# A change to a kernel

A Trainium2 kernel in Tile. Each change is traced through the code before it is run; then its result is given, and at the end why.

## The inputs

From the reference program:

~~~python
D_MODEL = 1024
BATCH = 1
SEQ = 128
DEPTH = 2
DEC_BATCH = 1
DEC_SEQ = 256
PAST_LEN = 128
GRID_W = 64
D_FF = 2816
S5_WIDTH = 512
S5_GROUP = 16
S5_GROUPS = S5_WIDTH // S5_GROUP
S5_STATE = 64
CONV_WIDTH = 256
CONV_K = 31
SG_WIDTH = 256
SG_CHUNK = 128
SG_HEADS = 4
SG_HEAD_DIM = SG_WIDTH // SG_HEADS
N_BRANCH = 3
IN_COLS = S5_WIDTH + 2 * CONV_WIDTH + 2 * SG_WIDTH
N_MOD = 9
EPS = 1e-6
kernel_name = 'hybrid_s5_conv_sgmlp_diffusion_step'
_first_inputs = setup_inputs
_narrow_inputs = setup_inputs
~~~

The reference program's inputs, by name, type and shape:

~~~text
x_prompt: float32 [1, 128, 1024]
x_sample: float32 [1, 256, 1024]
state_ssm: float32 [1, 2, 2, 32, 64, 2]
c: float32 [1, 1024]
c_ctx: float32 [1024]
w_mod: float32 [2, 1024, 9216]
b_mod: float32 [2, 9216]
norm_g: float32 [2, 3, 1024]
ffn_w1: float32 [2, 2, 1024, 5632]
ffn_w2: float32 [2, 2, 2816, 1024]
w_in: float32 [2, 1024, 1536]
w_gate: float32 [2, 1024, 3072]
b_gate: float32 [2, 3072]
s5_a_re: float32 [2, 2, 32, 64]
s5_a_im: float32 [2, 2, 32, 64]
s5_log_dt: float32 [2, 2, 32]
s5_b_re: float32 [2, 2, 32, 64, 16]
s5_b_im: float32 [2, 2, 32, 64, 16]
s5_c_re: float32 [2, 2, 32, 16, 64]
s5_c_im: float32 [2, 2, 32, 16, 64]
s5_d: float32 [2, 512]
s5_w_glu: float32 [2, 512, 512]
w_br_a: float32 [2, 512, 1024]
conv_w: float32 [2, 31, 256]
conv_b: float32 [2, 256]
conv_ln_g: float32 [2, 256]
conv_ln_b: float32 [2, 256]
w_br_b: float32 [2, 256, 1024]
sg_ln_g: float32 [2, 256]
sg_ln_b: float32 [2, 256]
sg_w: float32 [2, 4, 128, 128]
sg_b: float32 [2, 4, 128]
w_br_c: float32 [2, 256, 1024]
w_out: float32 [2, 1024, 1024]
final_g: float32 [1024]
~~~

## The kernel

This version passes the check below. Parts that the changes do not touch are left out, as marked.

~~~python
import math
from collections import deque
from functools import partial
from contextlib import ExitStack, nullcontext
import concourse.bass as bass
import concourse.tile as tile
from concourse import mybir
from concourse._compat import with_exitstack
from concourse.masks import make_identity
F32 = mybir.dt.float32
F32R = mybir.dt.float32r
I32 = mybir.dt.int32
AF = mybir.ActivationFunctionType
ALU = mybir.AluOpType
PSUM = bass.MemoryType.PSUM
DRAM = bass.MemoryType.DRAM
P = 128
DEPTH = 2
D = 1024
KD = D // P
NCTX = 128
NLAT = 256
NT = NCTX + NLAT
NX = NT + 2
SEGS = ((0, 0, NCTX), (1, NCTX, NT))
GRID_W = 64
DFF = 2816
FT = DFF // P
CHUNKS = ((0, 8), (8, 16), (16, 22))
NMOD = 9
EPS = 1e-6
G = 32
H = 16
PS = 64
TC = 8
CC = NCTX // TC
CL = NLAT // TC
NCH = CC + CL
EC = CC + 1
EL = CL + 1
NE = EC + EL
CONV_K = 31
PADW = CONV_K // 2
CW = NT + 3 * PADW
CO = CW - 2 * PADW
WU = 1024
MG = 2048
TWO_PI = 2.0 * math.pi
GELU_A = 0.044715
GELU_S = 2.0 * math.sqrt(2.0 / math.pi)
@with_exitstack
def hybrid_step(ctx: ExitStack, tc: tile.TileContext, I, pos_r, pos_c, y_prompt, y_sample, new_state):
    nc = tc.nc
    act, dve, pool, pe = nc.scalar, nc.vector, nc.gpsimd, nc.tensor
    ctx.enter_context(tc.manual_schedule(engines={mybir.EngineType.PE}))
    cst = ctx.enter_context(tc.tile_pool(name="cst", bufs=1))
    wrp = ctx.enter_context(tc.tile_pool(name="wrp", bufs=3))
    whp = ctx.enter_context(tc.tile_pool(name="whp", bufs=3))
    hp = ctx.enter_context(tc.tile_pool(name="hp", bufs=1))
    ap_ = ctx.enter_context(tc.tile_pool(name="ap", bufs=8))
    tp = ctx.enter_context(tc.tile_pool(name="tp", bufs=2))
    mx = ctx.enter_context(tc.tile_pool(name="mx", bufs=1))
    sp = ctx.enter_context(tc.tile_pool(name="sp", bufs=1))
    ps_mm = ctx.enter_context(tc.tile_pool(name="ps_mm", bufs=4, space=PSUM))
    ps_ax = ctx.enter_context(tc.tile_pool(name="ps_ax", bufs=2, space=PSUM))
    ps_tb = ctx.enter_context(tc.tile_pool(name="ps_tb", bufs=2, space=PSUM))
    drm = ctx.enter_context(tc.tile_pool(name="drm", bufs=1, space=DRAM))
    def mm_bank():
        return ps_mm.tile([P, 512], F32, tag="mm", name="mm")
    def ax_bank():
        return ps_ax.tile([P, 512], F32, tag="ax", name="ax")
    def tb_bank():
        return ps_tb.tile([P, 512], F32, tag="tb", name="tb")
    def tmp(name, n=NT):
        if n <= 16:
            return tp.tile([P, n], F32, tag="tiny", name=name, bufs=8)
        return tp.tile([P, n], F32, tag="t", name=name, bufs=11)
    def c4(shape, name):
        return sp.tile(shape, F32, tag="c4", name=name, bufs=5)
    def c3(shape, name):
        return sp.tile(shape, F32, tag="c3", name=name, bufs=5)
    def c2(shape, name):
        return sp.tile(shape, F32, tag="c2", name=name, bufs=7)
    def m6(shape, name, dt=F32):
        return mx.tile(shape, dt, tag="m6", name=name, bufs=4)
    def s1(shape, name):
        return sp.tile(shape, F32, tag="s1", name=name, bufs=7)
    def tt(out, a, b, op, eng=None):
        (eng or dve).tensor_tensor(out, a, b, op=op)
    def mul(out, a, b, eng=None):
        tt(out, a, b, ALU.mult, eng)
    def add(out, a, b, eng=None):
        tt(out, a, b, ALU.add, eng)
    def sub(out, a, b, eng=None):
        tt(out, a, b, ALU.subtract, eng)
    def ts_(out, a, s1, s2=None, op0=ALU.mult, op1=None):
        if s2 is None:
            dve.tensor_scalar(out, a, s1, None, op0=op0)
        else:
            dve.tensor_scalar(out, a, s1, s2, op0=op0, op1=op1)
    def stt(out, a, s, b, op0=ALU.mult, op1=ALU.add):
        dve.scalar_tensor_tensor(out, a, s, b, op0=op0, op1=op1)
    def split(full, hi, lo):
        act.activation(hi, full, AF.Copy)
        sub(lo, full, hi.bitcast(F32))
    ident = cst.tile([P, P], F32, tag="ident", name="ident")
    make_identity(nc, ident)
    ones = cst.tile([P, P], F32, tag="ones", name="ones")
    pool.memset(ones, 1.0)
    eps_t = cst.tile([P, 1], F32, tag="eps", name="eps_t")
    pool.memset(eps_t, EPS)
    def transpose(out, in_, rows):
        pe.transpose(out, in_, ident[:rows, :rows])
    early = {"on": True}
    def ahead():
        return nullcontext() if early["on"] else tc.high_priority()
    def wraw(src, kt, ncol):
        raw = wrp.tile([P, WU], F32, tag="wr", name="wr")
        with ahead():
            nc.sync.dma_start(
                raw[:, : kt * ncol].rearrange("p (k c) -> p k c", c=ncol),
                src.rearrange("(k p) c -> p k c", p=P),
            )
        return raw
    def emit_unit(src):
        kt, ncol = src.shape[0] // P, src.shape[1]
        raw = wraw(src, kt, ncol)
        n = kt * ncol
        hi = whp.tile([P, WU], F32R, tag="wh", name="wh")
        lo = whp.tile([P, WU], F32R, tag="wl", name="wl")
        with ahead():
            split(raw[:, :n], hi[:, :n], lo[:, :n])
        return (
            hi[:, :n].rearrange("p (k c) -> p k c", c=ncol),
            lo[:, :n].rearrange("p (k c) -> p k c", c=ncol),
        )
    LOOK = 2
# ... lines 138 to 140 left out
    def prefetch(i):
        while len(ready) <= min(i, len(seq) - 1):
            ready.append(emit_unit(seq[len(ready)]))
    def next_unit(src):
        i = state["i"]
        state["i"] = i + 1
        assert str(seq[i]) == str(src), (i, seq[i], src)
        prefetch(i + LOOK)
        u = ready[i]
        ready[i] = None
        return u
    def proj_srcs(srcs):
        n = srcs[0].shape[0] // P
        return [s[k0 * P : k1 * P, :] for k0, k1 in kparts(n) for s in srcs]
    def mm3(out, w, x, k, cols, first, last):
        wh, wl = w
        xh, xl = x
        pe.matmul(out, wh[:, k, cols], xh, start=first, stop=False)
        pe.matmul(out, wh[:, k, cols], xl, start=False, stop=False)
        pe.matmul(out, wl[:, k, cols], xh, start=False, stop=last)
        for _ in range(3):
            if small:
                small.popleft()()
    small = deque()
    def flush():
        while small:
            small.popleft()()
    def mcols(m):
        return slice(m * P, (m + 1) * P)
    tracks = []
    def track(gen, rate, start=0):
        tracks.append([gen, rate, -start * rate])
    def tick():
        flush()
        for t in list(tracks):
            t[2] += t[1]
            while t[2] >= 1.0:
                t[2] -= 1.0
                try:
                    next(t[0])
                except StopIteration:
                    tracks.remove(t)
                    break
    def drain():
        for t in tracks:
            for _ in t[0]:
                pass
        tracks.clear()
    def kparts(n):
        return [(k, min(k + 4, n)) for k in range(0, n, 4)]
# ... lines 191 to 206 left out
    x = [cst.tile([P, NT], F32, tag=f"x{k}", name=f"x{k}") for k in range(KD)]
    tok = {}
    def load_tokens():
        posr = tmp("posr", 4 * (NLAT // GRID_W)).rearrange("p (k r) -> p k r", k=4)
        posc = tmp("posc", 4 * GRID_W).rearrange("p (k c) -> p k c", k=4)
        raws = []
        for t in range(3):
            raw = c4([P, D], "xraw")
            src = I["x_prompt"][0] if t == 0 else I["x_sample"][0, (t - 1) * P : t * P, :]
            nc.sync.dma_start(raw, src)
            raws.append(raw)
        nc.scalar.dma_start(posr, pos_r)
        nc.scalar.dma_start(posc, pos_c)
        tok["x"] = raws, posr, posc
    def tokens(k):
# ... lines 222 to 229 left out
        if k < 4:
            pv = posr[:, k, :].unsqueeze(2).to_broadcast([P, nr, GRID_W])
        else:
            pv = posc[:, k - 4, :].unsqueeze(1).to_broadcast([P, nr, GRID_W])
        add(xv, bv, pv)
    pv_t = []
# ... lines 236 to 257 left out
    def load_vectors(l, rows, rows2):
        b = ax_bank()
        transpose(b[:, :P], rows, P)
        pv = cst.tile([P, P], F32, tag=f"pv{l}", name=f"pv{l}")
        act.activation(pv, b[:, :P], AF.Copy)
        pv_t.append(pv)
        b = ax_bank()
        transpose(b[:, :76], rows2, 76)
        bm = cst.tile([P, 76], F32, tag=f"bm{l}", name=f"bm{l}")
        act.activation(bm, b[:, :76], AF.Copy)
        bm_t.append(bm)
    def svec(l, i):
        return bm_t[l][:, 72 + i : 73 + i]
    silu_c = cst.tile([P, KD, 32], F32, tag="silu_c", name="silu_c")
    def cond_rows():
        pool.memset(silu_c, 0.0)
        crow = tmp("crow", P)[:16, :]
        nc.scalar.dma_start(crow[0:8, :], I["c_ctx"].rearrange("(k p) -> k p", p=P))
        nc.scalar.dma_start(crow[8:16, :], I["c"][0].rearrange("(k p) -> k p", p=P))
        return crow
    def load_cond(crow):
        b = ax_bank()
        transpose(b[:, :16], crow, 16)
        for s in range(2):
            act.activation(silu_c[:, :, s], b[:, 8 * s : 8 * s + 8], AF.Silu)
    mod_t = [cst.tile([P, 72, 2], F32, tag=f"mod{l}", name=f"mod{l}") for l in range(DEPTH)]
    sc_t = [[cst.tile([P, KD, 2], F32, tag=f"sc{l}{i}", name=f"sc{l}{i}") for i in range(3)] for l in range(DEPTH)]
    gt_t = [[cst.tile([P, KD, 2], F32, tag=f"gt{l}{i}", name=f"gt{l}{i}") for i in range(3)] for l in range(DEPTH)]
    def mod_group(l, q):
# ... lines 287 to 297 left out
        def load(k):
            raws = []
            for src in parts:
                raw = c4([P, WU], "modw") if half and k > 3 else m6([P, WU], "modw")
                dst = raw.rearrange("p (a c) -> p a c", a=2) if half else raw
                with ahead():
                    nc.sync.dma_start(dst, src[k * P : (k + 1) * P])
                raws.append(raw)
            return raws
        if half:
# ... lines 308 to 323 left out
        ev = sp.tile([P, 512], F32, tag="c2", name="modev", bufs=7)
# ... lines 325 to 330 left out
        for s, c0 in enumerate(starts):
            j0 = c0 // P
            bias = bm_t[l][:, j0 : j0 + nb].unsqueeze(2).to_broadcast([P, nb, 2])
            add(mod_t[l][:, j0 : j0 + nb, :], src[:, :, s, 0:2], bias)
    pick = cst.tile([P, 2, 32], F32, tag="pick", name="pick")
    pool.memset(pick, 0.0)
    for s_ in range(2):
        pool.memset(pick[:, s_, s_ : s_ + 1], 1.0)
    def mod_wide(l, c0, n=WU):
        acc = [c4([P, WU], f"macc{s}") for s in range(2)]
        for k in range(KD):
            raw = m6([P, WU], "modw")
            nc.sync.dma_start(raw, I["w_mod"][l][k * P : (k + 1) * P, c0 : c0 + WU])
            for s in range(2):
                if k == 0:
                    act.activation(acc[s], raw, AF.Copy, scale=silu_c[:, k, s : s + 1])
                else:
                    stt(acc[s], raw, silu_c[:, k, s : s + 1], acc[s])
                yield
        w = WU // 4
# ... lines 351 to 364 left out
    def mod_out(l, b, starts, w):
        nb = w // P
        ev = sp.tile([P, 512], F32, tag="c2", name="modev", bufs=7)
        act.activation(ev[:, :w], b[:, :w], AF.Copy)
        b2 = ax_bank()
        for j in range(nb):
            transpose(b2[:, j * P : (j + 1) * P], ev[:, j * P : (j + 1) * P], P)
        src = b2[:, :w].rearrange("p (b s r) -> p b s r", s=4, r=32)
        for s, c0 in enumerate(starts):
            j0 = c0 // P
            bias = bm_t[l][:, j0 : j0 + nb].unsqueeze(2).to_broadcast([P, nb, 2])
            add(mod_t[l][:, j0 : j0 + nb, :], src[:, :, s, 0:2], bias)
    def mod_vec(l, i):
        return mod_t[l][:, 8 * i : 8 * i + 8, :]
    def norm_scale(l, i, k0=0, k1=KD):
        g = pv_t[l][:, 8 * i + k0 : 8 * i + k1].unsqueeze(2).to_broadcast([P, k1 - k0, 2])
        stt(sc_t[l][i][:, k0:k1, :], mod_vec(l, 3 * i + 1)[:, k0:k1, :], 1.0, g, op0=ALU.add, op1=ALU.mult)
    def gate_scale(l, i):
        ts_(gt_t[l][i], mod_vec(l, 3 * i + 2), 1.0 if i == 1 else 0.5)
    class Stats:
        def __init__(self):
            self.acc = None
            self.std = tmp("std", 4)
            self.loaded = False
        def on(self, m):
            sq = tmp("sq")
            act.activation(sq, x[m], AF.Square)
            if m == 0:
                self.acc = sq
            elif m < KD - 1:
                nacc = tmp("sqacc") if m == 1 else self.acc
                add(nacc, self.acc, sq)
                self.acc = nacc
            else:
                self.last = sq
            if m == 4 and not self.loaded:
                self.preload(sq)
        def preload(self, t):
            act.activation(self.std[:, 3:4], t[:, 0:1], AF.Sqrt, bias=eps_t)
            self.loaded = True
        def finish(self, b):
            cs = [slice(t * P, (t + 1) * P) for t in range(3)]
            for t in range(3):
                pe.matmul(b[:, t : t + 1], self.acc[:, cs[t]], ones[:, 0:1], start=True, stop=False)
                pe.matmul(b[:, t : t + 1], self.last[:, cs[t]], ones[:, 0:1], start=False, stop=True)
            act.activation(self.std[:, :3], b[:, :3], AF.Sqrt, bias=eps_t, scale=1.0 / D)
            self.rstd = tmp("rstd", 4)
            dve.reciprocal(self.rstd, self.std)
    def diag_rows(cols):
        dg = tmp("diag")
        for t in range(3):
            ts_(dg[:, t * P : (t + 1) * P], ident, cols[:, t : t + 1])
        return dg
    def bcast_diag(dg):
        b = ax_bank()
        pe.matmul(b[:, :NT], ones, dg, start=True, stop=True)
        return b
    def warm(n):
        b = tb_bank()
        for _ in range(n):
            pe.matmul(b[:, :P], ident, ident, start=True, stop=True)
    class Lead:
        def __init__(self, l, i):
            self.sh = mod_vec(l, 3 * i)
            self.sc = sc_t[l][i]
            self.st = Stats()
            self.xs = []
            self.hs = []
        def raw(self):
            k = len(self.xs)
            hi = ap_.tile([P, NX], F32R, tag="ah", name="xh")
            lo = ap_.tile([P, NX], F32R, tag="al", name="xl")
            dve.tensor_copy(hi[:, NT:], self.sh[:, k, :])
            sub(lo[:, NT:], self.sh[:, k, :], hi[:, NT:].bitcast(F32))
            for s, a, e in SEGS:
                act.activation(hi[:, a:e], x[k][:, a:e], AF.Copy, scale=self.sc[:, k, s : s + 1])
                stt(
                    lo[:, a:e], x[k][:, a:e], self.sc[:, k, s : s + 1], hi[:, a:e].bitcast(F32),
                    op0=ALU.mult, op1=ALU.subtract,
                )
            self.xs.append((hi, lo))
        def steps(self):
# ... lines 447 to 454 left out
            for k in range(KD):
# ... lines 456 to 458 left out
                hi = hp.tile([P, NT], F32R, tag=f"hh{k}", name=f"hh{k}")
                lo = hp.tile([P, NT], F32R, tag=f"hl{k}", name=f"hl{k}")
                mul(t, x[k], rb)
                for s, a, e in SEGS:
                    sc, sh = self.sc[:, k, s : s + 1], self.sh[:, k, s : s + 1]
                    if k % 2:
                        ts_(t[:, a:e], t[:, a:e], sc, sh, op0=ALU.mult, op1=ALU.add)
                    else:
                        act.activation(t[:, a:e], t[:, a:e], AF.Identity, scale=sc, bias=sh)
                split(t, hi, lo)
                self.hs.append((hi, lo))
            yield
        def start(self):
            track(self.steps(), 1.0)
        def proj(self, src):
            return proj([src], self.xs, NX, True)
        def result(self, b):
            t = tmp("ld")
            s = tmp("lds", 2)
            with tc.high_priority():
                mul(t, b[:, :NT], self.rb)
                act.activation(s, b[:, NT:NX], AF.Copy)
            return t, s
    KW = 0
    class First:
        def __init__(self):
            self.st = Stats()
            self.hs = []
        def root(self):
            self.st.finish(ax_bank())
            self.dg = diag_rows(self.st.rstd)
        def bcast(self):
            self.rb = bcast_diag(self.dg)
            self.xr = []
        def scale(self, k0):
            for k in range(k0, k0 + 4):
                t = ap_.tile([P, NX], F32, tag="al", name="xr")[:, :NT]
                mul(t, self.rb[:, :NT], x[k])
                self.xr.append(t)
        def half(self, k0, then=None):
            sh, sc = mod_vec(0, 0), sc_t[0][0]
            def low(k):
                hi, lo = self.hs[k]
                sub(lo, self.xr[k], hi.bitcast(F32))
            for k in range(k0, k0 + 4):
                t = self.xr[k]
                hi = hp.tile([P, NT], F32R, tag=f"hh{k}", name=f"hh{k}")
                lo = hp.tile([P, NT], F32R, tag=f"hl{k}", name=f"hl{k}")
                for s, a, e in SEGS:
                    ts_(t[:, a:e], t[:, a:e], sc[:, k, s : s + 1], sh[:, k, s : s + 1], op0=ALU.mult, op1=ALU.add)
                act.activation(hi, t, AF.Copy)
                self.hs.append((hi, lo))
# ... lines 511 to 515 left out
    def residual(l, i, m, b):
        for s, a, e in SEGS:
            stt(x[m][:, a:e], b[:, a:e], gt_t[l][i][:, m, s : s + 1], x[m][:, a:e])
    def a_pair():
        hi = ap_.tile([P, NX], F32R, tag="ah", name="ah")
        lo = ap_.tile([P, NX], F32R, tag="al", name="al")
        return hi[:, :NT], lo[:, :NT]
    def ffn_srcs(l, j):
        w1 = I["ffn_w1"][l, j]
        w2 = I["ffn_w2"][l, j]
        for c0, c1 in CHUNKS:
            for f in range(c0, c1, 2):
                gu = [w1[:, f * P : (f + 2) * P], w1[:, DFF + f * P : DFF + (f + 2) * P]]
                if f == 0 and (l, j) == (0, 0):
                    yield from proj_srcs(gu)
                else:
                    for s in gu:
                        yield from proj_srcs([s])
            for n in range(4):
                yield from proj_srcs([w2[c0 * P : c1 * P, n * 2 * P : (n + 1) * 2 * P]])
    def ffn(l, j, i, ld, nxt, more=None):
        w1 = I["ffn_w1"][l, j]
        w2 = I["ffn_w2"][l, j]
        lead = 0 if more else 4
        if lead:
            ld.start()
        for ci, (c0, c1) in enumerate(CHUNKS):
            acts = []
            for f in range(c0, c1, 2):
                gu = [w1[:, f * P : (f + 2) * P], w1[:, DFF + f * P : DFF + (f + 2) * P]]
                sg = []
                av = []
                if f == 0 and more:
                    bg, bu = proj(gu, ld.hs, NT, True, more)
                else:
                    bg = ld.proj(gu[0]) if f < lead else proj([gu[0]], ld.hs)
                    bu = None
                for m in range(2):
                    if f < lead:
                        t, sh = ld.result(bg[m])
                        for s, a, e in SEGS:
                            act.activation(t[:, a:e], t[:, a:e], AF.Silu, bias=sh[:, s : s + 1])
                    else:
                        t = tmp("sg")
                        act.activation(t, bg[m][:, :NT], AF.Silu)
                    sg.append(t)
                if bu is None:
                    bu = ld.proj(gu[1]) if f == 0 else proj([gu[1]], ld.hs, kfirst=f == 2)
                for m in range(2):
                    if f < lead - 2:
                        t, sh = ld.result(bu[m])
                        for s, a, e in SEGS:
                            stt(t[:, a:e], t[:, a:e], sh[:, s : s + 1], sg[m][:, a:e], op0=ALU.add, op1=ALU.mult)
                    else:
                        t = tmp("av")
                        mul(t, bu[m][:, :NT], sg[m])
                    av.append(t)
                for m in range(2):
                    hl = a_pair()
                    split(av[m], *hl)
                    acts.append(hl)
            last = ci == len(CHUNKS) - 1
            final = isinstance(nxt, Final)
            for n in range(4):
                if final and last and n == 2:
                    track(nxt.steps(), 1.0)
                bs = proj([w2[c0 * P : c1 * P, n * 2 * P : (n + 1) * 2 * P]], acts)
                if last and n == 2 and not final:
                    drain()
                for m in range(2):
                    residual(l, i, 2 * n + m, bs[m])
                    if last:
                        nxt.st.on(2 * n + m)
                        if n >= 2 or final:
                            nxt.raw()
        if not final:
            while len(nxt.xs) < KD:
                nxt.raw()
    ms_d = [drm.tile([P, G, 2, P], F32, tag=f"ms{l}", name=f"ms{l}") for l in range(DEPTH)]
    my_d = [drm.tile([P, G, 2, P], F32, tag=f"my{l}", name=f"my{l}") for l in range(DEPTH)]
    k_d = [drm.tile([G, H, 15, H], F32, tag=f"kd{l}", name=f"kd{l}") for l in range(DEPTH)]
    mi_d = [drm.tile([P, G, P], F32, tag=f"mi{l}", name=f"mi{l}") for l in range(DEPTH)]
    rot_d = [drm.tile([P, 4, 2, G // 4, NE], F32, tag=f"rot{l}", name=f"rot{l}") for l in range(DEPTH)]
    rho_d = [drm.tile([P, 4, G // 4, NE], F32, tag=f"rhod{l}", name=f"rhod{l}") for l in range(DEPTH)]
    px_d = [drm.tile([P, 2, 2, TC, G], F32, tag=f"px{l}", name=f"px{l}") for l in range(DEPTH)]
    NG = DEPTH * G
    rho = cst.tile([P, NG], F32, tag="rho", name="rho")
    q_t = cst.tile([P, 2, NG], F32, tag="q_t", name="q_t")
    e8 = cst.tile([P, 2, NG], F32, tag="e8", name="e8")
    LO, HI = slice(0, PS), slice(PS, P)
    def cmul(o_r, o_i, a, b, shape, alloc):
        t1 = alloc(shape, "cm1")
        t2 = alloc(shape, "cm2")
        mul(t1, a[0], b[0])
        mul(t2, a[1], b[1])
        sub(o_r, t1, t2)
        t3 = alloc(shape, "cm1")
        t4 = alloc(shape, "cm2")
        mul(t3, a[0], b[1])
        mul(t4, a[1], b[0])
        add(o_i, t3, t4)
    LN2 = math.log(2.0)
    MAGIC = 12582912.0
    def exp_(out, a, w):
        xx, kk, rr, pp = (w[:, i] for i in range(4))
        ts_(xx, a, -87.0, 88.0, op0=ALU.max, op1=ALU.min)
        ts_(kk, xx, 1.0 / LN2)
        ts_(kk, kk, MAGIC, op0=ALU.add)
        ts_(kk, kk, -MAGIC, op0=ALU.add)
        h1 = 0.693359375
        stt(rr, kk, -h1, xx)
        stt(rr, kk, h1 - LN2, rr)
        cf = [1.0 / math.factorial(n) for n in range(8, -1, -1)]
        ts_(pp, rr, cf[0], cf[1], op0=ALU.mult, op1=ALU.add)
        for c_ in cf[2:]:
            mul(pp, pp, rr)
            ts_(pp, pp, c_, op0=ALU.add)
        ts_(xx.bitcast(I32), kk, 127.0, 8388608.0, op0=ALU.add, op1=ALU.mult)
        mul(out, pp, xx)
    def s5_params_in(q):
        raw = c2([NG, 3, 2, PS], "s5raw")
        ldt = tmp("s5ldt", 2)[:NG, :]
        for l in range(DEPTH):
            r = slice(l * G, (l + 1) * G)
            q.dma_start(raw[r, 0], I["s5_a_re"][l].rearrange("d g p -> g d p"))
            q.dma_start(raw[r, 1], I["s5_a_im"][l].rearrange("d g p -> g d p"))
            q.dma_start(ldt[r, :], I["s5_log_dt"][l].rearrange("d g -> g d"))
        return raw, ldt
    def s5_params(raw, ldt):
        q = nc.gpsimd
        dt = tmp("s5dt", 2)[:NG, :]
        sc = tmp("s5sc", 8)[:NG, :]
        exp_(dt, ldt, sc.rearrange("p (i n) -> p i n", i=4))
        dve.tensor_copy(raw[:, 2], dt.unsqueeze(2).to_broadcast([NG, 2, PS]))
        b = tb_bank()
        for i in range(3):
            transpose(b[:, i * NG : (i + 1) * NG], raw[:, i].rearrange("r d p -> r (d p)"), NG)
        a3 = s1([P, 3, NG], "a3")
        act.activation(a3.rearrange("p i n -> p (i n)"), b[:, : 3 * NG], AF.Copy)
        are, aim, dtb = a3[:, 0], a3[:, 1], a3[:, 2]
        small = c4([P, 18, NG], "small")
        u, mag, th, kk, r, y, sn, cs, t, t2, den, nr = (small[:, i] for i in range(12))
        e1, e2, e4 = small[:, 12:14], small[:, 14:16], small[:, 16:18]
        mul(u, are, dtb)
        exp_(mag, u, small[:, 12:16])
        mul(t, mag, mag)
        mul(t, t, t)
        mul(rho, t, t)
        yield
        mul(th, aim, dtb)
        ts_(kk, th, 1.0 / TWO_PI)
        ts_(kk, kk, MAGIC, op0=ALU.add)
        ts_(kk, kk, -MAGIC, op0=ALU.add)
        p1 = 6.28125
        stt(r, kk, -p1, th)
        stt(r, kk, -(TWO_PI - p1), r)
        ts_(r, r, 0.5)
        mul(y, r, r)
        def horner(acc, cf):
            ts_(acc, y, cf[0], cf[1], op0=ALU.mult, op1=ALU.add)
            for c_ in cf[2:]:
                mul(acc, acc, y)
                ts_(acc, acc, c_, op0=ALU.add)
        f = math.factorial
        horner(sn, [(-1.0) ** n / f(2 * n + 1) for n in range(7, -1, -1)])
        horner(cs, [(-1.0) ** n / f(2 * n) for n in range(7, -1, -1)])
        mul(sn, sn, r)
        mul(t, sn, sn)
        ts_(e1[:, 0], t, -2.0, 1.0, op0=ALU.mult, op1=ALU.add)
        mul(t, sn, cs)
        ts_(e1[:, 1], t, 2.0)
        yield
        pw = c4([P, 2, TC + 1, NG], "pw")
        dve.memset(pw[:, 0, 0], 1.0)
        dve.memset(pw[:, 1, 0], 0.0)
        mul(pw[:, 0, 1], mag, e1[:, 0])
        mul(pw[:, 1, 1], mag, e1[:, 1])
        br, bi = pw[:, 0, 1], pw[:, 1, 1]
        mul(den, are, are)
        mul(t, aim, aim)
        add(den, den, t)
        dve.reciprocal(den, den)
        ts_(nr, br, -1.0, op0=ALU.add)
        mul(t, nr, are)
        mul(t2, bi, aim)
        add(t, t, t2)
        mul(q_t[:, 0], t, den)
        mul(t, bi, are)
        mul(t2, nr, aim)
        sub(t, t, t2)
        mul(q_t[:, 1], t, den)
        yield
        done = 1
        while done < TC:
            m = done
            base = [pw[:, i, done].unsqueeze(1).to_broadcast([P, m, NG]) for i in range(2)]
            new = slice(done + 1, done + 1 + m)
            cmul(pw[:, 0, new], pw[:, 1, new], [pw[:, i, 1 : 1 + m] for i in range(2)], base, [P, m, NG], s1)
            done += m
        lo_i = slice(TC - 1, None, -1), slice(1, TC + 1)
        hi_i = slice(0, TC), slice(TC, 0, -1)
        for w in range(2):
            px = c4([P, DEPTH, 2, TC, G], "px")
            for i in range(2):
                for rows, ix in ((LO, lo_i[w]), (HI, hi_i[w])):
                    src = pw[rows, i, ix, :].rearrange("p n (l g) -> p l n g", l=DEPTH)
                    for l in range(DEPTH):
                        act.activation(px[rows, l, i], src[:, l], AF.Copy)
            for l in range(DEPTH):
                q.dma_start(px_d[l][:, w], px[:, l])
        yield
        cur = e1
        for nx in (e2, e4, e8):
            cmul(nx[:, 0], nx[:, 1], [cur[:, 0], cur[:, 1]], [cur[:, 0], cur[:, 1]], [P, NG], s1)
            cur = nx
    def s5_rotations(l):
        rot = [c4([P, EL, G], f"rot{i}") for i in range(2)]
        dve.memset(rot[0][:, 0], 1.0)
        dve.memset(rot[1][:, 0], 0.0)
        for i in range(2):
            dve.tensor_copy(rot[i][:, 1], e8[:, i, l * G : (l + 1) * G])
        done = 1
        while done < CL:
            m = done
            base = [rot[i][:, done].unsqueeze(1).to_broadcast([P, m, G]) for i in range(2)]
            new = slice(done + 1, done + 1 + m)
            cmul(rot[0][:, new], rot[1][:, new], [rot[i][:, 1 : 1 + m] for i in range(2)], base, [P, m, G], c2)
            done += m
            yield
        for gb in range(4):
            ro = c3([P, 2, GB, NE], "ro")
            for i in range(2):
                src = rot[i][:, :, gb * GB : (gb + 1) * GB].rearrange("p e g -> p g e")
                act.activation(ro[:, i, :, :EC], src[:, :, :EC], AF.Copy)
                act.activation(ro[:, i, :, EC:], src, AF.Copy)
            nc.gpsimd.dma_start(rot_d[l][:, gb], ro)
            rh = c2([P, GB, NE], "rh")
            g0 = l * G + gb * GB
            act.activation(rh, rho[:, g0 : g0 + GB].unsqueeze(2).to_broadcast([P, GB, NE]), AF.Copy)
            pool.memset(rh[:, :, 0:1], 0.0)
            pool.memset(rh[:, :, EC : EC + 1], 0.0)
            nc.gpsimd.dma_start(rho_d[l][:, gb], rh)
    GB = 8
    GS = 4
    def s5_tables(l):
        q = nc.gpsimd
        px = []
        for w in range(2):
            t = c2([P, 2, TC, G], "pxl")
            q.dma_start(t, px_d[l][:, w])
            px.append(t)
        psx, pyx = px
        def load_bc(gb):
            gs = slice(gb * GB, (gb + 1) * GB)
            braw = s1([P, 2, GB, H], "braw")
            for i, nm in enumerate(("s5_b_re", "s5_b_im")):
                for d in range(2):
                    q.dma_start(braw[d * PS : (d + 1) * PS, i], I[nm][l, d, gs].rearrange("g p h -> p g h"))
            cr = s1([P, 2, 2, PS], "cr")
            for i, nm in enumerate(("s5_c_re", "s5_c_im")):
                for d in range(2):
                    q.dma_start(cr[:, i, d, :], I[nm][l, d, gs].rearrange("g h p -> (g h) p"))
            return braw, cr
# ... lines 779 to 782 left out
        for gb in range(G // GB):
# ... lines 784 to 791 left out
            bb = c2([P, 2, GB, 2 * H], "bb")
            pool.memset(bb, 0.0)
            lg = slice(l * G + g0, l * G + g0 + GB)
            qr = q_t[:, 0, lg].unsqueeze(2).to_broadcast([P, GB, H])
            qi = q_t[:, 1, lg].unsqueeze(2).to_broadcast([P, GB, H])
            cmul(bb[:, 0, :, :H], bb[:, 1, :, :H], [qr, qi], [braw[:, 0], braw[:, 1]], [P, GB, H], s1)
            bp = c2([P, 2, GB, 2 * H], "bp")
            pool.memset(bp, 0.0)
            for i in range(2):
                act.activation(bp[LO, i, :, :H], bb[LO, i, :, :H], AF.Copy)
# ... lines 802 to 807 left out
            for sb in range(GB // GS):
                s0 = sb * GS
                def pexp(tab, i):
                    v = tab[:, i, :, g0 + s0 : g0 + s0 + GS]
                    return v.rearrange("p n g -> p g n").unsqueeze(3).to_broadcast(sh)
                def vec(v):
                    return v[:, s0 : s0 + GS, :H].unsqueeze(2).to_broadcast(sh)
                c_r, c_i = vec(cT[:, 0]), vec(cT[:, 1])
                b_r, b_i = vec(bb[:, 0]), vec(bb[:, 1])
# ... lines 817 to 890 left out
    def gelu_sig(t, src):
        act.activation(t, src, AF.Square, scale=math.sqrt(GELU_A))
        stt(t, t, 1.0, src, op0=ALU.add, op1=ALU.mult)
        act.activation(t, t, AF.Sigmoid, scale=GELU_S)
    def cols(w, c0):
        return w[:, c0 : c0 + 2 * P]
    def jc(v):
        return v.rearrange("p (j c) -> p j c", j=TC)
    LAST = [
# ... lines 900 to 902 left out
    def mixer_srcs(l):
        w_in, w_gate = I["w_in"][l], I["w_gate"][l]
        for c0 in (0, 256, 1024, 1280, 768, 512):
            yield from proj_srcs([cols(w_in, c0)])
        for n in range(4):
            yield from proj_srcs([cols(w_gate, 2 * D + n * 2 * P)])
            yield from proj_srcs([cols(I["w_br_c"][l], n * 2 * P)])
        for n in range(4):
            yield from proj_srcs([cols(w_gate, D + n * 2 * P)])
        for op, n in LAST:
            w = {"gate": w_gate, "glu": I["s5_w_glu"][l], "a": I["w_br_a"][l], "b": I["w_br_b"][l]}[op]
            yield from proj_srcs([cols(w, n * 2 * P)])
        for n in range(4):
            yield from proj_srcs([cols(I["w_out"][l], n * 2 * P)])
    def mixer(l, ld, nxt):
        pv = pv_t[l]
        w_in = I["w_in"][l]
        w_gate = I["w_gate"][l]
        bq = nc.scalar
        gq = nc.gpsimd
        tq = nc.sync
        srow = s1([P, 2, PS, 2], "srow")[:G]
        gq.dma_start(srow, I["state_ssm"][0, l].rearrange("d g p r -> g d p r"))
        h0 = s1([P, 2, G], "h0")
        zd = drm.tile([G, H, TC, NCH], F32, tag=f"z_d{l}", name="z_d")
        yd = drm.tile([NT, G * H], F32, tag=f"y_d{l}", name="y_d")
# ... lines 929 to 944 left out
        U = m6([P, G, NCH], "U")
# ... lines 946 to 951 left out
        def fl(v):
            return v.rearrange("p g e -> p (g e)")
        def load_to(q):
            d = st5[q]
            d["rot"] = c3([P, 2, GB, NE], "m_rot")
            tq.dma_start(d["rot"], rot_d[l][:, q])
            d["rh"] = c2([P, GB, NE], "m_rho")
            tq.dma_start(d["rh"], rho_d[l][:, q])
            d["ms"] = []
            for s in range(2):
                t = c4([P, GS, 2, P], "m_ms")
                tq.dma_start(t, ms_d[l][:, q * GB + s * GS : q * GB + (s + 1) * GS])
                d["ms"].append(t)
        def state_in():
            b = tb_bank()
            for i in range(2):
                transpose(b[:, i * G : (i + 1) * G], srow[:, :, :, i].rearrange("g d p -> g (d p)"), G)
            act.activation(h0.rearrange("p r g -> p (r g)"), b[:, : 2 * G], AF.Copy)
        def to_state(q):
            d = st5[q]
            gs = slice(q * GB, (q + 1) * GB)
            XS = c3([P, 2, GB, NE], "m_xs")
            d["xs"] = XS
            pool.memset(XS[:, :, :, 0:1], 0.0)
            act.activation(XS[:, :, :, EC], h0[:, :, gs], AF.Copy)
            def product(i, g, b):
                pe.matmul(
                    b[:, g * NCH : (g + 1) * NCH],
                    d["ms"][g // GS][:, g % GS, i, :],
                    U[:, q * GB + g, :],
                    start=True,
                    stop=True,
                )
            def take(i, b):
                bv = b[:, : GB * NCH].rearrange("p (g c) -> p g c", c=NCH)
                act.activation(XS[LO, i, :, 1:EC], bv[LO, :, :CC], AF.Copy)
                act.activation(XS[LO, i, :, EC + 1 :], bv[LO, :, CC:], AF.Copy)
                act.activation(XS[HI, i, :, 1:EC], bv[HI, :, CC - 1 :: -1], AF.Copy)
                act.activation(XS[HI, i, :, EC + 1 :], bv[HI, :, NCH - 1 : CC - 1 : -1], AF.Copy)
            for i in range(2):
                b = tb_bank()
                for g in range(GB):
                    small.append(partial(product, i, g, b))
                small.append(partial(take, i, b))
        def rotate(q, part):
            d = st5[q]
# ... lines 998 to 1010 left out
        def scan(q, i):
# ... lines 1012 to 1015 left out
            if i == 0:
                rh = fl(d["rh"])
                dve.tensor_tensor_scan(fl(xr), rh, fl(t1), 0.0, op0=ALU.mult, op1=ALU.add)
                dve.tensor_tensor_scan(fl(xi), rh, fl(t3), 0.0, op0=ALU.mult, op1=ALU.add)
                d["hh"] = c3([P, 2, GB, NCH], "m_hh")
            hh = d["hh"]
# ... lines 1022 to 1029 left out
        def load_from(q):
            d = st5[q]
            d["my"] = []
            for s in range(2):
                t = c4([P, GS, 2, P], "m_my")
                tq.dma_start(t, my_d[l][:, q * GB + s * GS : q * GB + (s + 1) * GS])
                d["my"].append(t)
            d["mi"] = c4([P, GB, P], "m_mi")
            tq.dma_start(d["mi"], mi_d[l][:, q * GB : (q + 1) * GB])
        def from_state(q):
# ... lines 1040 to 1056 left out
            def take():
                ysb = c2([P, TC, 4, H], "m_ysb")
                bv = b.rearrange("p (g i h) -> p i g h", g=4, h=H)
                yv = yd.rearrange("(c i) f -> c i f", i=TC)
                for half in range(2):
                    r = slice(64 * half, 64 * half + NCH)
                    act.activation(ysb[r], bv[r], AF.Copy)
                    f0 = q * P + 64 * half
                    bq.dma_start(yv[:, :, f0 : f0 + 64], ysb[r].rearrange("c i g h -> c i (g h)"))
                d["yt"] = c2([P, 3, P], "m_yt")
                gq.dma_start(d["yt"], yd[:, q * P : (q + 1) * P].rearrange("(t p) f -> p t f", p=P))
            small.extend(partial(product, g) for g in range(4))
            small.append(take)
        def activate(t):
            b = tb_bank()
# ... lines 1072 to 1084 left out
        def ctx_states():
            b = tb_bank()
            for i in range(2):
                transpose(b[:G, i * P : (i + 1) * P], fin[:, i, :], P)
            frow = s1([P, 2, PS, 2], "frow")[:G]
            for i in range(2):
                act.activation(
                    frow[:, :, :, i], b[:G, i * P : (i + 1) * P].rearrange("g (d p) -> g d p", d=2), AF.Copy
                )
            gq.dma_start(new_state[0, l].rearrange("d g p r -> g d p r"), frow)
        sg = {}
        def sg_prep():
            sg["w"] = c2([P, 4, P], "sgw")
            gq.dma_start(sg["w"], I["sg_w"][l].rearrange("h q k -> q h k"))
            sg["b"] = s1([P, 2, P], "sgb")
            for h in range(4):
                gq.dma_start(
                    sg["b"][(h % 2) * 64 : (h % 2) * 64 + 64, h // 2, :], I["sg_b"][l, h].partition_broadcast(64)
                )
        def sg_weights():
            b = tb_bank()
            for h in range(4):
                transpose(b[:, h * P : (h + 1) * P], sg["w"][:, h, :], P)
            sg["wt"] = c2([P, 4, P], "sgt")
            act.activation(sg["wt"].rearrange("p h q -> p (h q)"), b, AF.Copy)
# ... lines 1110 to 1122 left out
        def sg_gelu():
            v = sg["v"]
            sg["g"] = c3([P, 3 * 2 * P], "vga")
            gelu_sig(sg["g"], v.rearrange("p t c -> p (t c)"))
        def sg_norm():
# ... lines 1128 to 1132 left out
            for t in range(3):
                dve.bn_stats(bs[:, t, :], v[:, t, :])
            for t in range(3):
                dve.bn_aggr(mv[:, t, :], bs[:, t, :])
            rs = tmp("vrs", 3)
            act.activation(rs, mv[:, :, 1], AF.Sqrt, bias=eps_t)
            dve.reciprocal(rs, rs)
            nb = tmp("vnb", 3)
            stt(nb, mv[:, :, 0], -1.0, rs, op0=ALU.mult, op1=ALU.mult)
# ... lines 1142 to 1146 left out
        def sg_u(part):
            if part == 0:
                for m in range(2):
                    g_ = tmp("ga")
                    gelu_sig(g_, us[m])
                    sg[m] = g_
            else:
                for m in range(2):
                    mul(us[m], us[m], sg[m])
# ... lines 1156 to 1189 left out
        def conv_taps(j0, j1):
            for j in range(j0, j1):
                for m, pad in enumerate(pads):
                    w = pv[:, 58 + 2 * j + m : 59 + 2 * j + m]
                    if j == 0:
                        acc = tmp("cacc", CO)
                        ts_(acc, pad[:, 0:CO], w, pv[:, 52 + m : 53 + m], op0=ALU.mult, op1=ALU.add)
                        cv.append(acc)
                    else:
                        stt(cv[m], pad[:, j : j + CO], w, cv[m])
        cst_ = {}
        def conv_mean():
            b = ax_bank()
            cst_["b"] = b
            for m in range(2):
                pe.matmul(b[:, :CO], ones, cv[m], start=(m == 0), stop=(m == 1))
        def conv_center():
            cst_["sq"] = []
            for m in range(2):
                stt(cv[m], cst_["b"][:, :CO], -1.0 / 256, cv[m])
                s = tmp("csq", CO)
                act.activation(s, cv[m], AF.Square)
                cst_["sq"].append(s)
        TOK = (0, NCTX + PADW, NCTX + PADW + P)
        def conv_var():
            b = ax_bank()
            for t in range(3):
                c = slice(TOK[t], TOK[t] + P)
                for m in range(2):
                    pe.matmul(b[:, t : t + 1], cst_["sq"][m][:, c], ones[:, 0:1], start=(m == 0), stop=(m == 1))
            sd = tmp("csd", 3)
            act.activation(sd, b[:, :3], AF.Sqrt, bias=eps_t, scale=1.0 / 256)
            rs = tmp("crs", 3)
            dve.reciprocal(rs, sd)
            cst_["dg"] = diag_rows(rs)
        def conv_bcast():
            cst_["rb"] = bcast_diag(cst_["dg"])
        def conv_scale():
            cst_["cn"] = []
            for m in range(2):
                cn = tmp("cn")
                for a, c0, n in ((0, 0, NCTX), (NCTX, NCTX + PADW, NLAT)):
                    mul(cn[:, a : a + n], cst_["rb"][:, a : a + n], cv[m][:, c0 : c0 + n])
                act.activation(cn, cn, AF.Identity, scale=pv[:, 54 + m : 55 + m], bias=pv[:, 56 + m : 57 + m])
                s = tmp("cs")
                act.activation(s, cn, AF.Sigmoid)
                cst_["cn"].append((cn, s))
        def conv_out():
            ybt = m6([P, 4, NT], "yb", F32R)
            for m, (cn, s) in enumerate(cst_["cn"]):
                mul(cn, cn, s)
                hl = ybt[:, 2 * m], ybt[:, 2 * m + 1]
                split(cn, *hl)
                ybs.append(hl)
# ... lines 1244 to 1290 left out
        state_in()
        track(side(), 1.0)
        bu = ld.proj(cols(w_in, 1024))
        for m in range(2):
# ... lines 1295 to 1313 left out
            act.activation(v[:, t, :], b3[t][:, : 2 * P], AF.Copy)
        bb2 = proj([cols(w_in, 768)], hs)
        sig = []
        for m in range(2):
            pad = tmp("pad", CW)
            pool.memset(pad, 0.0)
            pads.append(pad)
            s = tmp("csg")
            act.activation(s, bb2[m][:, :NT], AF.Sigmoid)
            sig.append(s)
        ba = proj([cols(w_in, 512)], hs)
        for m in range(2):
            pad = pads[m]
            c0 = 2 * PADW + NCTX
            mul(pad[:, PADW : PADW + NCTX], ba[m][:, :NCTX], sig[m][:, :NCTX])
            mul(pad[:, c0 : c0 + NLAT], ba[m][:, NCTX:NT], sig[m][:, NCTX:])
        def gate(br, n):
            bs = proj([cols(w_gate, br * D + n * 2 * P)], hs)
            out = []
            for m in range(2):
                i = br * KD + 2 * n + m
                out.append((bs[m][:, :NT], pv[:, 24 + i : 25 + i]))
            return out
        acc = [None] * KD
        for n in range(4):
            gts = []
            for src, bias in gate(2, n):
                gt = tmp("gt")
                act.activation(gt, src, AF.Sigmoid, bias=bias)
                gts.append(gt)
            bs = proj([cols(I["w_br_c"][l], n * 2 * P)], ycs)
            for m in range(2):
                i = 2 * n + m
                acc[i] = ap_.tile([P, NT], F32, tag="ah" if i < 4 else "al", name="acc")
                mul(acc[i], bs[m][:, :NT], gts[m])
        gbs = []
        for n in range(4):
            if n % 2 == 0:
                gbt = m6([P, 4, NT], "gate_b")
            for m, (src, bias) in enumerate(gate(1, n)):
                gt = gbt[:, 2 * (n % 2) + m]
                act.activation(gt, src, AF.Sigmoid, bias=bias)
                gbs.append(gt)
        terms = [2] * KD
        merged = [None] * KD
        def merge(m, bank, g):
            mul(g, bank, g)
            add(acc[m], acc[m], g)
            terms[m] -= 1
            if terms[m] == 0:
                hi = hp.tile([P, NT], F32R, tag=f"hh{m}", name=f"hh{m}")
                lo = hp.tile([P, NT], F32R, tag=f"hl{m}", name=f"hl{m}")
                split(acc[m], hi, lo)
                merged[m] = hi, lo
        gts = []
        yfs = []
        for op, n in LAST:
            if op == "gate":
                banks = gate(0, n)
                for bank, bias in banks:
                    gt = tmp("gt")
                    act.activation(gt, bank, AF.Sigmoid, bias=bias)
                    gts.append(gt)
            elif op == "glu":
                bs = proj([cols(I["s5_w_glu"][l], n * 2 * P)], yas)
                for m in range(2):
                    s = tmp("cs")
                    act.activation(s, bs[m][:, :NT], AF.Sigmoid)
                    y = ygs[2 * n + m]
                    mul(y, y, s)
                    hl = a_pair()
                    split(y, *hl)
                    yfs.append(hl)
            else:
                bs = proj([cols(I["w_br_" + op][l], n * 2 * P)], yfs if op == "a" else ybs)
                for m in range(2):
                    i = 2 * n + m
                    merge(i, bs[m][:, :NT], gts[i] if op == "a" else gbs[i])
        drain()
        for n in range(4):
            bs = proj([cols(I["w_out"][l], n * 2 * P)], merged)
            for m in range(2):
                residual(l, 1, 2 * n + m, bs[m])
                nxt.st.on(2 * n + m)
                nxt.raw()
    def mod_all(l, qs, after):
        for q in qs:
            yield from mod_group(l, q)
            after(l, q)
    def mod_wides(l, qs, after):
        for q in qs:
            for c0 in range(q * MG, min((q + 1) * MG, NMOD * D), WU):
                yield from mod_wide(l, c0)
            after(l, q)
    def after_mod(l, q):
        if isinstance(q, tuple):
            norm_scale(l, 0, 4 * q[1], 4 * q[1] + 4)
        elif q == 0:
            norm_scale(l, 0)
        elif q == 1:
            gate_scale(l, 0)
        elif q == 2:
            norm_scale(l, 1)
            gate_scale(l, 1)
        elif q == 3:
            norm_scale(l, 2)
        else:
            gate_scale(l, 2)
    def tables(l):
        if l == 0:
            yield from s5_params(*s5_in)
        yield from s5_rotations(l)
        yield from s5_tables(l)
    for l in range(DEPTH):
        seq += list(ffn_srcs(l, 0)) + list(mixer_srcs(l)) + list(ffn_srcs(l, 1))
    class Final:
        def __init__(self):
            self.st = Stats()
            self.xo = []
        def raw(self):
            k = len(self.xo)
            t = hp.tile([P, NT], F32, tag=f"hh{k}", name=f"xo{k}")
            ts_(t, x[k], pv_t[0][:, 120 + k : 121 + k])
            self.xo.append(t)
        def turn(self, ks, banks):
            for t, b in enumerate(banks):
                for k in ks:
                    transpose(b[:, (k % 4) * P : (k % 4 + 1) * P], self.xo[k][:, t * P : (t + 1) * P], P)
        def steps(self):
            yield
            self.lo = [ax_bank(), ax_bank(), tb_bank()]
            self.turn(range(4), self.lo)
            yield
            self.hi = [tb_bank(), mm_bank(), mm_bank()]
            yield
            self.turn((4, 5), self.hi)
            yield
        def out(self):
            self.st.finish(mm_bank())
            self.turn((6, 7), self.hi)
            for t in range(3):
                o = wrp.tile([P, D], F32, tag="wr", name=f"yo{t}")
                r = self.st.rstd[:, t : t + 1]
                ts_(o[:, :512], self.lo[t], r)
                act.activation(o[:, 512:], self.hi[t], AF.Copy, scale=r)
                dst = y_prompt[0] if t == 0 else y_sample[0, (t - 1) * P : t * P, :]
                (nc.sync if t != 1 else nc.scalar).dma_start(dst, o)
    W0, W1, W2, W3, MA, MB, MC, PARTS = 0, 0, 0, 0, 4, 1, 1, (0, 3, 6, 1)
    crow = cond_rows()
    load_tokens()
    rows0 = vector_rows(0, nc.gpsimd)
    ld = First()
    mods = mod_all(0, [(0, 0)], after_mod)
    with tc.manual_schedule(engines={mybir.EngineType.Activation, mybir.EngineType.DVE, mybir.EngineType.SP}):
        load_cond(crow)
        ld.st.preload(ones)
        for k in range(KD):
            tokens(k)
            if k:
                ld.st.on(k - 1)
        ld.st.on(KD - 1)
        W0 and warm(W0)
        next(mods)
        s5_in = s5_params_in(nc.sync)
        for k in range(MA):
            next(mods)
        W1 and warm(W1)
        ld.root()
        for k in range(MB):
            next(mods)
        load_vectors(0, *rows0)
        for k in range(MC):
            next(mods)
        ld.bcast()
        ld.scale(0)
        for k in range(9 - MA - MB - MC):
            next(mods)
        W2 and warm(W2)
        for _ in mods:
            pass
        W3 and warm(W3)
        ld.half(0, partial(prefetch, 0))
        prefetch(1)
        rest = mod_all(0, [(0, 1)], after_mod)
        next(rest)
        ld.scale(4)
    def second_half():
        yield from rest
        ld.half(4)
        early["on"] = False
        yield
    def other_vectors():
        rows1 = vector_rows(1, nc.gpsimd)
        yield
        load_vectors(1, *rows1)
        yield
    second = second_half()
    parts = deque(PARTS)
    def more():
        for _ in range(parts.popleft() if parts else 0):
            next(second)
    track(other_vectors(), 0.25, 8)
    for l in range(DEPTH):
        if l == 0:
            track(mod_all(0, [1], after_mod), 0.6)
            track(mod_all(0, [2, 3], after_mod), 0.4, 17)
            track(tables(0), 0.82, 4)
        else:
            track(tables(1), 0.78, 4)
            track(mod_all(1, [3, 4], after_mod), 0.6, 14)
        nxt = Lead(l, 1)
        ffn(l, 0, 0, ld, nxt, None if l else more)
        ld, nxt = nxt, Lead(l, 2)
        mixer(l, ld, nxt)
        if l == 0:
            track(mod_all(0, [4], after_mod), 1.0)
            track(mod_all(1, [0], after_mod), 0.4, 14)
            track(mod_wides(1, [1, 2], after_mod), 0.9, 14)
        ld, nxt = nxt, Lead(l + 1, 0) if l + 1 < DEPTH else Final()
        ffn(l, 1, 2, ld, nxt)
        ld = nxt
    ld.out()
_INS = [
    "x_prompt", "x_sample", "state_ssm", "c", "c_ctx", "w_mod", "b_mod", "norm_g", "ffn_w1", "ffn_w2",
    "w_in", "w_gate", "b_gate", "s5_a_re", "s5_a_im", "s5_log_dt", "s5_b_re", "s5_b_im", "s5_c_re", "s5_c_im",
    "s5_d", "s5_w_glu", "w_br_a", "conv_w", "conv_b", "conv_ln_g", "conv_ln_b", "w_br_b",
    "sg_ln_g", "sg_ln_b", "sg_w", "sg_b", "w_br_c", "w_out", "final_g",
]
_OUTS = [
    ((1, NCTX, D), "float32"),
    ((1, NLAT, D), "float32"),
    ((1, DEPTH, 2, G, PS, 2), "float32"),
]
def _positions():
    import numpy as np
    quarter = D // 4
    omega = (1.0 / (np.float32(10000.0) ** (np.arange(quarter, dtype=np.float32) / np.float32(quarter)))).astype(
        np.float32
    )
    def emb(n):
        ang = np.arange(n, dtype=np.float32)[:, None] * omega[None, :]
        e = np.concatenate([np.sin(ang), np.cos(ang)], axis=-1).astype(np.float32)
        return np.ascontiguousarray(e.T.reshape(4, P, n).transpose(1, 0, 2))
    return emb(NLAT // GRID_W), emb(GRID_W)
def kernel(**inputs):
    import numpy as _np
    import concourse.bacc as _bacc
    import concourse.tile as _tile
    from concourse import mybir as _mybir
    from concourse.bass_utils import run_bass_kernel_spmd as _run
    nc = _bacc.Bacc("TRN2", target_bir_lowering=False, num_devices=1)
    arrays, ins, pos, args = {}, {}, [], []
    for name in _INS:
        a = _np.ascontiguousarray(inputs[name])
        arrays[f"in_{name}_dram"] = a
        ins[name] = nc.dram_tensor(
            f"in_{name}_dram", a.shape, _mybir.dt.from_np(a.dtype), kind="ExternalInput"
        ).ap()
    for name, a in zip(("pos_r", "pos_c"), _positions()):
        arrays[f"in_{name}_dram"] = a
        pos.append(nc.dram_tensor(f"in_{name}_dram", a.shape, F32, kind="ExternalInput").ap())
    for i, (shape, dtype) in enumerate(_OUTS):
        dt = _mybir.dt.from_np(_np.dtype(dtype))
        args.append(nc.dram_tensor(f"out_{i}_dram", shape, dt, kind="ExternalOutput").ap())
    with _tile.TileContext(nc) as tc:
        hybrid_step(tc, ins, *pos, *args)
    r = _run(nc, [arrays], core_ids=[0])
    return tuple(r.results[0][f"out_{i}_dram"] for i in range(len(_OUTS)))
~~~

## The check

Each version is built for the chip and then run in the instruction-level simulator with its race detector on. The run must end, and the outputs must be finite and agree with the reference within bounds. A version can fail by a data race, a semaphore race, a deadlock, NaN or inf, wrong values, a read of memory that it has not written, or a refusal by the build. The simulator fills memory that was never written with NaN and refuses most reads of bytes that still belong to an earlier tile. Tile gives a tile its slot at its first write; tiles of one tag take their slots in the order in which the code first writes them, while other ready work may be reordered; a deadlock over slots is found when the kernel is built. The race detector takes semaphore waits and drains, with what follows from them, as order. Queue order serves between TensorE's matmuls and transposes, except in the row-tile case below; on another engine it does not order a compute instruction's write after an earlier compute instruction's read, whatever the distance. It also counts as data races, when nothing orders them, two engines on one PSUM bank and 32-partition quadrant, reads included; two matmuls from different row tiles of one tiling mode into one bank and quadrant; and two Pool instructions in which different Q7 cores both read or both write the same 16 partitions, the cores being counted from each operand's start partition. A wait on an engine's compute instruction covers its earlier compute instructions. Most reads of SBUF or PSUM bytes last written under another tensor's name are refused, padding included.

## Change 1, to the kernel above

~~~diff
--- before.py
+++ after.py
@@ -1515,7 +1515,7 @@
     track(other_vectors(), 0.25, 8)
     for l in range(DEPTH):
         if l == 0:
-            track(mod_all(0, [1], after_mod), 0.6)
+            track(mod_all(0, [1], after_mod), 0.6, 6)
             track(mod_all(0, [2, 3], after_mod), 0.4, 17)
             track(tables(0), 0.82, 4)
         else:
~~~

### Trace

1. The one hunk changes `track(mod_all(0, [1], after_mod), 0.6)` to `track(..., 0.6, 6)`, which delays the emission of modulation group 1 of layer 0. It touches `mod_t[0]`, `gt_t[0][0]`, the pool tags that `mod_group` uses (`m6`, `c2` "modev", probably `ax` banks), and the trace order against `residual` in `ffn(0, 0, 0, ...)`. No shape, operand or instruction changes.

2. What the group writes. With `MG = 2048`, group 1 spans columns 2048 to 4095, so `j0 = c0 // P` runs over 16 to 31 of `mod_t[0]`. That is `mod_vec(0, 2)` and `mod_vec(0, 3)`. After the group's last yield, `after(l, q)` with `q == 1` runs `gate_scale(l, 0)`: `ts_(gt_t[l][i], mod_vec(l, 3 * i + 2), ...)`. This is the only writer of `gt_t[0][0]`. Its first reader is `residual(l, i, m, b)`: `stt(x[m][:, a:e], b[:, a:e], gt_t[l][i][:, m, s : s + 1], x[m][:, a:e])`. The question is whether the write is still traced before that read.

3. The counter. `tracks.append([gen, rate, -start * rate])` starts the counter at -3.6, where it was 0. Each `tick()` adds 0.6 and calls `next` for each whole unit. After T ticks the old count of calls is floor(0.6 T) and the new count is floor(0.6 (T - 6)). In the new version T = 7 gives 0.6 and no call, T = 8 gives 1.2 and the first call, and T = 16 gives about 6 calls.

4. Calls the group needs. `mod_group` is partly left out. The prologue bounds it: for `(0, 0)` the calls are `next(mods)` 1 + MA 4 + MB 1 + MC 1 + (9 - 6) 3 = 10 without exhaustion. For `(0, 1)` they are `next(rest)` 1 plus PARTS 0 + 3 + 6 + 1 = 10, of which the last is the yield after `ld.half(4)`. So `rest` yields 10 times, and the write by `after` falls on call 11. If the full-width group has the same 10 yields, the old schedule reaches call 11 at 0.6 T ≥ 11, T = 19, and the new one at T = 25. The yield count of the non-half branch is not printed.

5. Ticks before the first residual. `proj` is left out, so the place of `tick()` is not visible. The weight units of chunk `(0, 8)` can be counted. Each `w1` source has 8 k-tiles, so `kparts(8)` gives 2 units. The trips f = 0, 2, 4 and 6 each take 2 sources × 2 = 4 units, 16 in all. The first `w2` projection has rows 0 to 1023, which is 2 more units. The first `residual(0, 0, 0, bs[0])` is traced after unit 18.

6. The count against the passing constant. At one tick per unit, 18 ticks at 0.6 give 10.8, so 10 calls, one short of step 4's 11. The passing code passes, so either the full group ends on call 10 or fewer, or `proj` ticks slightly more often. A cross-check comes from `track(nxt.steps(), 1.0)` in the final FFN. It is registered at n == 2 of chunk `(16, 22)`, with 2 projections × `kparts(6)` = 4 units left, and `Final.steps` has 4 yields with no `drain()` when `final` holds. That fits one tick per unit exactly. With about 18 ticks the group ends near call 10, and the rate 0.6 leaves a margin of one or two ticks.

7. New schedule at the reader. At T = 18 the counter total is -3.6 + 10.8 = 7.2, so 7 calls. The group loads and multiplies KD = 8 k-tiles (`load(k)`) before its evacuation, and the half groups take 10 yields. Seven calls fall short of `gate_scale(0, 0)`. The only `drain()` in `ffn` is under `if last and n == 2 and not final`, in chunk 2, far after the chunk-0 residuals. `flush()` empties only `small`. So the `stt` in `residual` for m = 0 and 1 is traced while `gt_t[0][0]` has no writer. Dependencies follow trace order, so the later `ts_` becomes a write after that read, and the read meets bytes never written under the name `gt00`.

8. Build-time alternatives. Tile gives a slot at first write, and `gt00` is now read before any write, so the builder might refuse it or find a cycle. The printed lines do not decide this, and the Trainium skill does not say. On slot overlap, the group-1 track now ends near T = 23 to 25, while `mod_all(0, [2, 3])` makes its first call at 0.4 (T - 17) ≥ 1, T = 20. Both draw from `m6` with `bufs=4`. How many tiles each holds across a yield lies in the left-out lines, so a slot deadlock is possible but not shown.

9. Other readers. `mod_vec(0, 3)` is read by `nxt.raw()` only in the last chunk after `drain()`, which closes that case. `bm_t[0]` and `silu_c` are written in the prologue.

10. Weighing. The read of `gt_t[0][0]` before `gate_scale(0, 0)` follows from trace order on every schedule, given about one tick per unit, and it ranks first. A build refusal or an `m6` deadlock would come earlier but rests on unseen lines. A pass needs many more ticks than step 6 supports. The forecast is an unwritten read in the first `residual`.

Verdict before the run: it reads memory that it has not written, or goes out of bounds (chance of passing: 17 in 100).

### Result

The version read memory that it had not written, or went out of bounds.

~~~text
RuntimeError: Attempt to read data for sbuf tensor gt00_118 (id: 26) accessed memory that's uninitialized
~~~

## Trying a fix

Step 7 found it: `gt00_118` is `gt_t[0][0]`, read by the first `residual` before `gate_scale(0, 0)`. The start of 6 stays; rate 1.0 gives 12 calls by tick 18, against 10 in the passing version and 7 in the failing one.

~~~diff
--- before.py
+++ after.py
@@ -1516,5 +1516,5 @@
     for l in range(DEPTH):
         if l == 0:
-            track(mod_all(0, [1], after_mod), 0.6, 6)
+            track(mod_all(0, [1], after_mod), 1.0, 6)
             track(mod_all(0, [2, 3], after_mod), 0.4, 17)
             track(tables(0), 0.82, 4)
~~~

From tick 15 on, `T - 6` is at least `0.6 * T`, so the group is no later at the first residual than in the passing version, if that falls near tick 18. It also likely ends before groups 2 and 3 start. The risk is the denser use of `m6`, `c2` and `ax` beside `tables(0)` and `other_vectors`. At tick 15 both schedules have made 9 calls, which makes a new deadlock over slots unlikely. Chance of passing: 88 in 100.

The patched version passed the check.

The run confirms that rate 1.0 with the start of 6 completes the group in time and brings no new deadlock; it fixes neither the tick of the first residual nor the yield count, and the patched version was not run on a chip. One count of the try is off by one: the counter adds 0.6 in floating point and stands just under 1.0 at tick 5, so the passing version has made 8 calls at tick 15, not 9; the 10 calls by tick 18 stand. The patch cures the fault by tick count alone, and how many ticks it has to spare rests on the left-out lines of `mod_group` and `proj`. The delay stays, while the slower pace of 0.6 is given up. `track(mod_all(0, [4], after_mod), 1.0)` similarly has to reach `gate_scale(0, 2)` before its first residual.

## Why change 1 failed

The rule comes from the code: the tracks emit instructions while the kernel is traced, so a producer must be emitted before its reader for Tile to make the reader wait for it. Before the change, only the track's finishing in time protected the `residual` lines; no `drain()` stands between the group and the first of them.

A chip would be harmed too (not run): stale SBUF bytes serve as the gate, and the product is added in place into `x[m]`.

The trace in hindsight. The forecast was right. Step 7 decided it, with step 2 naming the sole writer and first reader of `gt_t[0][0]`. Steps 4 to 7 rested on left-out lines: the yield count of `mod_group` and the place of `tick()` in `proj` were inferred. Step 6's cross-check on `Final.steps` shows at least 4 ticks over 4 units and at most 3 in the first 2, because `self.turn((4, 5), self.hi)` needs `xo[4]` and `xo[5]`, which are made only after the n == 2 projection; it does not fix one tick per unit. The result also settles step 8: the build neither refused the read before a write nor found a slot deadlock on `m6`, since the simulator ran. The patched version passed with the start of 6 kept, so the delay is harmful only where the rate does not make up for it.

To carry over. When a change delays or slows a generator that emits instructions during tracing, count its calls up to the first reader of each tile it writes. Check that the write, or a `drain()`, is traced before that reader.
